# A change to a kernel

A Trainium2 kernel in Tile for eight cores. Each change is traced through the code before it is run; then its result is given, and at the end why.

## The inputs

From the reference program:

~~~python
D_MODEL = 1024
BATCH = 1
SEQ = 256
DEPTH = 2
CHUNK = 64
Q_BLOCK = 128
EPS = 1e-6
NEG_INF = -1e30
GM_WIDTH = 512
GM_GROUPS = 4
GM_CH = GM_WIDTH // GM_GROUPS
GM_SPAN = 128
MLA_HEADS = 4
MLA_Q_RANK = 256
MLA_KV_RANK = 128
MLA_NOPE = 128
MLA_ROPE = 64
MLA_V = 128
ROPE_THETA = 10000.0
DIFF_HEADS = 4
DIFF_HEAD = 64
DIFF_V = 2 * DIFF_HEAD
REL_BUCKETS = 32
REL_MAX_DIST = 128
N_BRANCH = 3
BRANCH_WIDTH = 512
FFN_DENSE = 2816
N_EXPERTS = 8
TOP_K = 2
FFN_EXPERT = 3584
N_DENSE = (DEPTH + 1) // 2
N_MOE = DEPTH // 2
A_COLS = 2 * GM_WIDTH
C_Q_COLS = DIFF_HEADS * 2 * DIFF_HEAD
C_K_COLS = DIFF_HEADS * 2 * DIFF_HEAD
C_V_COLS = DIFF_HEADS * DIFF_V
IN_SIZES = (A_COLS, MLA_Q_RANK, MLA_KV_RANK, MLA_ROPE, C_Q_COLS, C_K_COLS, C_V_COLS)
IN_SPLITS = tuple(int(v) for v in np.cumsum(IN_SIZES)[:-1])
IN_WIDTH = int(sum(IN_SIZES))
kernel_name = 'hybrid_gmlp_mla_diffattn_moe_encoder'
~~~

The reference program's inputs, by name, type and shape, before any split over the cores:

~~~text
x: bfloat16 [1, 256, 1024]
g_mix: bfloat16 [2, 1024]
w_in: bfloat16 [2, 1024, 3008]
gm_ln_g: bfloat16 [2, 512]
gm_ln_b: bfloat16 [2, 512]
gm_w_s: bfloat16 [2, 4, 128, 128]
gm_b_s: bfloat16 [2, 4, 128]
mla_g_cq: bfloat16 [2, 256]
mla_g_ckv: bfloat16 [2, 128]
mla_w_uq: bfloat16 [2, 256, 768]
mla_w_ukv: bfloat16 [2, 128, 1024]
diff_lq1: bfloat16 [2, 64]
diff_lk1: bfloat16 [2, 64]
diff_lq2: bfloat16 [2, 64]
diff_lk2: bfloat16 [2, 64]
diff_g_sub: bfloat16 [2, 128]
rel_bias: bfloat16 [32, 4]
w_gate: bfloat16 [2, 3, 1024, 1024]
b_gate: bfloat16 [2, 3, 1024]
w_branch: bfloat16 [2, 3, 512, 1024]
w_o: bfloat16 [2, 1024, 1024]
g_ffn: bfloat16 [2, 1024]
ffn_w1: bfloat16 [1, 1024, 2816]
ffn_w3: bfloat16 [1, 1024, 2816]
ffn_w2: bfloat16 [1, 2816, 1024]
moe_router: bfloat16 [1, 1024, 8]
moe_w1: bfloat16 [1, 8, 1024, 3584]
moe_w3: bfloat16 [1, 8, 1024, 3584]
moe_w2: bfloat16 [1, 8, 3584, 1024]
g_final: bfloat16 [1024]
~~~

## The kernel

This version passes the check below. Parts that the changes do not touch are left out, as marked.

~~~python
import math
from contextlib import ExitStack
import ml_dtypes
import numpy as np
import concourse.bass as bass
from concourse import mybir
BF = mybir.dt.bfloat16
FH = mybir.dt.float16
F32 = mybir.dt.float32
ALU = mybir.AluOpType
ACTF = mybir.ActivationFunctionType
AX = mybir.AxisListType
ALL = ("core_a", "core_b", "hbm")
HEAD = ("core_a", "core_b")
EPS = 1e-6
NRING = 13
DEPTH = 4
def input_shard_spec():
    return {
        "mla_w_uq": (None, None, HEAD),
        "mla_w_ukv": (None, None, HEAD),
        "gm_w_s": (None, HEAD, None, None),
# ... lines 23 to 30 left out
        "ffn_w3": (None, None, ALL),
        "ffn_w2": (None, ALL, None),
        "moe_w1": (None, ALL, None, None),
        "moe_w3": (None, ALL, None, None),
        "moe_w2": (None, ALL, None, None),
    }
def _consts():
    bf = ml_dtypes.bfloat16
    i = np.arange(128)
    ident = np.eye(128)
    tri = (i[:, None] < i[None, :]).astype(np.float32)
    cm = (i[:, None] // 64 <= i[None, :] // 64).astype(np.float32)
    iota = np.broadcast_to(i[None, :], (128, 128)).astype(np.float32)
    c128 = np.concatenate([ident, tri, cm, iota], 1).astype(bf)
    t = np.arange(256)
    msk = np.where(t[None, :] // 64 <= t[:, None] // 64, 0.0, -1e30).astype(bf)
    rel = np.arange(-255, 256)
    nb, me = 16, 8
    ret = np.where(rel > 0, nb, 0)
    n = np.abs(rel)
    nf = np.maximum(n, 1).astype(np.float32)
    large = me + (np.log(nf / np.float32(me)) / np.float32(math.log(128 / me)) * np.float32(nb - me)).astype(np.int32)
    large = np.minimum(large, nb - 1)
    buck = ret + np.where(n < me, n, large)
    oh = np.zeros((2, 32, 512), np.float32)
    for qb in range(2):
        j = np.arange(383)
        oh[qb][buck[j + 255 - 127 - 128 * qb], j] = 8.0
    oh = oh.reshape(64, 512).astype(bf)
    pos = np.arange(256, dtype=np.float32)
    inv = np.float32(10000.0) ** (-np.arange(0, 64, 2, dtype=np.float32) / np.float32(64))
    ang = pos[:, None] * inv[None, :]
    cos, sin = np.cos(ang).T, np.sin(ang).T
    cosT = np.concatenate([cos, cos], 0)
    sinT = np.concatenate([-sin, sin], 0)
    ropek = np.concatenate([cosT, sinT], 1).astype(np.float16)
    cs = np.concatenate([cosT, sinT], 0)
    ropeq = np.concatenate([cs[:, :128], cs[:, 128:]], 0).astype(np.float16)
    sel = np.zeros((8, 130), np.float32)
    sel[4:6, 0:128] = 1.0 / 128
    sel[0:4, 128] = 1.0 / 256
    sel[4:6, 129] = 1.0 / 128
    return c128, msk, oh, ropek, ropeq, sel
def kernel(tc, ins, outs):
    nc = tc.nc
    V, S, T, G = nc.vector, nc.scalar, nc.tensor, nc.gpsimd
# ... lines 77 to 80 left out
    qoff = qb * 128
    c128_np, msk_np, oh_np, ropek_np, ropeq_np, sel_np = _consts()
    c128_d = nc.inline_tensor(c128_np, name="c128_d")
    msk_d = nc.inline_tensor(msk_np, name="msk_d")
    oh_d = nc.inline_tensor(oh_np, name="oh_d")
    ropek_d = nc.inline_tensor(ropek_np, name="ropek_d")
    ropeq_d = nc.inline_tensor(ropeq_np, name="ropeq_d")
    sel_d = nc.inline_tensor(sel_np, name="sel_d")
    scr_d = nc.dram_tensor("scr_d", [128 * 512 + 512], F32)
    es = ExitStack()
    sb = es.enter_context(tc.sbuf_pool(name="sb", bufs=1))
    ring = es.enter_context(tc.sbuf_pool(name="ring", bufs=NRING))
    pp = es.enter_context(tc.psum_pool(name="pp", bufs=6))
    py = es.enter_context(tc.psum_pool(name="py", bufs=1))
    wk = es.enter_context(tc.sbuf_pool(name="wk", bufs=8))
    def t_(shape, name, dt=FH, tag=None):
        return sb.tile(shape, dt, name=name, tag=tag or name)
    def w_(shape, name, dt=F32):
        n = int(np.prod(shape[1:]))
        big = n * (4 if dt == F32 else 2) > 512
        full = wk.tile([128, 256], F32 if big else FH, name=name, tag="k1" if big else "k5")
        v = full[0:shape[0], :]
        if big and dt != F32:
            v = v.bitcast(dt)
        if not big and dt == F32:
            v = v.bitcast(F32)
        v = v[:, 0:n]
        if len(shape) == 3:
            v = v.rearrange("p (a b) -> p a b", a=shape[1])
        return v
    def slot(name):
        return ring.tile([128, 4096], BF, name=name, tag="r")
    cnt = [0]
    def ps(dt=F32, n=512):
        cnt[0] += 1
        return pp.tile([128, n], dt, name=f"ps{cnt[0]}", tag="p")
    xtok = t_([128, 2, 1024], "xtok", BF, tag="bigA")
    x2d = ins["x"][0]
    xtr = xtok[:]
    nc.sync.dma_start(out=xtok[:, 0, :], in_=x2d[0:128, :])
    nc.scalar.dma_start(out=xtok[:, 1, :], in_=x2d[128:256, :])
    c128 = t_([128, 4, 128], "c128", BF)
    nc.scalar.dma_start(out=c128[:], in_=c128_d[:, :].rearrange("p (a f) -> p a f", a=4))
    ident, tri, cmk, iota = c128[:, 0, :], c128[:, 1, :], c128[:, 2, :], c128[:, 3, :]
    gmr = t_([128, 8], "gmr", BF)
    nc.scalar.dma_start(out=gmr[:], in_=ins["g_mix"][0].rearrange("(p k) -> p k", k=8))
    sel_c = t_([8, 130], "sel_c", F32)
    nc.gpsimd.dma_start(out=sel_c[:], in_=sel_d[:, :])
    vrows = t_([64, 128], "vrows", BF)
    V.memset(vrows[:], 1.0)
    R_CQ, R_CKV, R_GF, R_GM1, R_BG, R_LNG, R_LNB, R_SUB = 0, 8, 12, 14, 15, 21, 23, 25
    SYN = mybir.DependencyInfo(mybir.DependencyClass.Sync, mybir.DependencyReason.DATA)
    order = []
    def big(o, i):
        d = nc.sync.dma_start(out=o, in_=i)
        if len(order) >= DEPTH:
            tc.add_manual_dep(d.ins, order[-DEPTH].ins.name, SYN, reason="pace")
        order.append(d)
        return d
    def vrow(r, n, src, w=128):
        nc.gpsimd.dma_start(out=vrows[r:r + n, 0:w], in_=src)
    Wl = {}
    def load_win(l):
        wlu = t_([128, 8, 128], f"wlu{l}", BF, tag="wlu")
        w = slot(f"win{l}")[:, 0:3584].rearrange("p (k f) -> p k f", k=8)
        Wl["wlu", l], Wl["win", l] = wlu, w
        src = ins["w_in"][l].rearrange("(p k) f -> p k f", k=8)
        c7 = (pid + 1) // 8
        def ld(o, off, n):
            big(o, src[:, :, bass.ds(off, n)])
# ... lines 151 to 157 left out
    def load_mid(l):
# ... lines 159 to 163 left out
        wb = sl[:, 1024:2048].rearrange("p (n k f) -> p n k f", n=2, k=4)
        c = t_([128, 128], f"wsp{l}", BF, tag="wsp")
        d = t_([64, 128], f"bsb{l}", BF, tag="bsb")
        Wl["wuq", l], Wl["wukv", l], Wl["wsp", l], Wl["bsb", l] = a, b, c, d
        Wl["wa", l], Wl["wb", l] = wa, wb
# ... lines 169 to 174 left out
    def dup_mid(l):
        sl, a = Wl["slm", l], Wl["wuq", l]
        G.tensor_copy(a[0:64, :, 192:224], a[0:64, :, 160:192])
        G.tensor_copy(a[0:64, :, 224:256], a[0:64, :, 128:160])
        G.tensor_copy(sl[64:128, 2048:3584], sl[0:64, 2048:3584])
    def dup_a(l):
        sl = Wl["slm", l]
        G.tensor_copy(sl[64:128, 0:1024], sl[0:64, 0:1024])
    def load_b(l):
# ... lines 184 to 196 left out
        for h in range(2):
            big(wo[:, h * 4:h * 4 + 4, :], wos[:, h * 4:h * 4 + 4, :])
    chunks = {}
    fw = {}
    def load_ffn13():
        for nm in ("ffn_w1", "ffn_w3"):
            fw[nm] = slot(nm)[:, 0:2816].rearrange("p (k f) -> p k f", k=8)
        for h in range(0, 8, 2):
            for nm in ("ffn_w1", "ffn_w3"):
                src = ins[nm][0].rearrange("(p k) f -> p k f", k=8)
                big(fw[nm][:, h:h + 2, :], src[:, h:h + 2, :])
    def load_ffn2():
        w = slot("ffn_w2")[:, 0:3072].rearrange("p (k f) -> p k f", k=3)
        fw["ffn_w2"] = w
        for m in range(2):
            big(w[:, m, :], ins["ffn_w2"][0, m * 128:m * 128 + 128])
        big(w[0:96, 2, :], ins["ffn_w2"][0, 256:352, :])
    def q_chunk(j):
        def f13(nm):
            def f():
                w = slot(f"{nm}_{j}")[:].rearrange("p (k f) -> p k f", k=8)
                chunks[nm, j] = w
                src = ins["moe_" + nm][0, 0, :, j * 512:(j + 1) * 512].rearrange("(k p) f -> p k f", p=128)
                for h in range(0, 8, 2):
                    big(w[:, h:h + 2, :], src[:, h:h + 2, :])
            return f
        def f2():
            w = slot(f"w2_{j}")[:].rearrange("p (k f) -> p k f", k=4)
            chunks["w2", j] = w
            src = ins["moe_w2"][0, 0, j * 512:(j + 1) * 512, :].rearrange("(k p) f -> p k f", p=128)
            for h in range(4):
                big(w[:, h:h + 1, :], src[:, h:h + 1, :])
        return [f13("w1"), f13("w3"), f2]
    pend = [load_ffn13, load_ffn2, lambda: load_win(1), lambda: load_mid(1), lambda: load_b(1)]
    for j in range(7):
        pend += q_chunk(j)
    def pump(n):
        for _ in range(n):
            if pend:
                pend.pop(0)()
# ... lines 237 to 258 left out
    latL = t_([128, 8, 256], "latL")
    gsL = t_([128, 8, 4], "gsL", F32)
    aL = t_([128, 8, 256], "aL")
    bL = t_([128, 8, 2, 128], "bL")
    cL = t_([128, 8, 128], "cL")
    mL = t_([128, 8, 256], "mL")
    m2L = t_([128, 8, 256], "m2L")
# ... lines 266 to 269 left out
    NS = 32
    semi = [0]
    with tc.collective(replica_groups=[list(range(8))], shared_outs=[b[:] for b in (xgL, stL, latL, gsL, aL, bL, cL, mL, m2L, ffL, fsL, stL2, lsL)], sems=NS) as cc:
        def send(dst, src, pat="R p f -> S p R f", kind="repeat", **kw):
            s = cc.sems[semi[0]]
            semi[0] += 1
            inc = cc.remote_dma_broadcast_einops(dst, src, remote_sem=s, **{kind: pat}, **kw)
            return s, inc, dst
        def send_pk(dst, src):
            return send(dst, src, "R (j k) f -> S (R j) k f", sizes={"k": 8})
        def send_row(dst, src):
            return send(dst, src, "R p f -> S (R p) f")
        def recv(h):
            cc.wait_inc(h[0], h[1], acquire=[h[2]])
        ms = ExitStack()
        ms.enter_context(tc.manual_schedule())
        S.preload_act_table_set("natural_log_exp_and_others")
        onesb = t_([128, 128], "onesb")
# ... lines 288 to 295 left out
        identh = t_([128, 128], "identh")
        gm0 = t_([128, 8], "gm0", F32)
        V.tensor_copy(gm0[:], gmr[:])
        def rstd(o, i, n):
            p = int(o.shape[0])
            S.activation(o, i, ACTF.Ln, scale=1.0 / n, bias=epst[0:p, :])
            return S.activation(o, o, ACTF.Exp, scale=-0.5)
        def row_stats(dst, x32, name):
            sq = w_([128, 256], name + "q", BF)
            S.activation(sq, x32, ACTF.Square)
            p = ps()
            T.matmul(p[0:1, 0:256], lhsT=onesb[:, 0:1], rhs=sq, start=True, stop=True)
            st = t_([1, 256], name + "s", F32)
            V.tensor_copy(st[:], p[0:1, 0:256])
            return send_row(dst, st[:])
        def rows_r(land, name):
            p = ps()
            T.matmul(p[:, 0:256], lhsT=onesf[0:8, :], rhs=land, start=True, stop=True)
            rb = t_([128, 256], f"rB{name}", F32, tag="rB")
            rstd(rb[:], p[:, 0:256], 1024)
            return rb
        def rows_rt(land, name):
            p = ps()
            for b in range(2):
                T.matmul(p[:, b:b + 1], lhsT=land[:, b * 128:(b + 1) * 128], rhs=onesf[0:8, 0:1], start=True, stop=True)
            rt = t_([128, 2], f"rt{name}", F32, tag="rt")
            rstd(rt[:], p[:, 0:2], 1024)
            return rt
        def sigm(o, x, o2=None):
            S.activation(x, x, ACTF.Exp, scale=-1.0)
            S.activation(x, x, ACTF.Ln, bias=1.0)
            S.activation(o, x, ACTF.Exp, scale=-1.0)
        def gelu_a(x, tmp):
            V.tensor_tensor(tmp, x, x, ALU.mult)
            V.tensor_scalar(tmp, tmp, 0.044715 * 1.5957691216057308, 1.5957691216057308, ALU.mult, ALU.add)
            V.tensor_tensor(tmp, tmp, x, ALU.mult)
            V.tensor_scalar(tmp, tmp, -40.0, None, ALU.max)
            sigm(tmp, tmp)
# ... lines 334 to 361 left out
        def vc(r, n=128):
            return vec[0:n, r:r + 1]
# ... lines 364 to 371 left out
        def prep_bias():
            rbs = t_([32, 128], "rbs", BF)
            V.tensor_copy(rbs[:], rbh[:, bass.ds(hd, 1)].to_broadcast([32, 128]))
            p = ps()
            T.matmul(p[:, 0:512], lhsT=rbs[:], rhs=oh[:], start=True, stop=True)
            tb = t_([128, 512], "tb", F32, tag="j2b")
            S.activation(tb[:], p[:, 0:512], ACTF.Copy)
            nc.gpsimd.dma_start(out=scr_d[0:128 * 512].rearrange("(p f) -> p f", f=512), in_=tb[:])
            bm = t_([128, 256], "bm", F32)
            Wl["bm"] = bm
            nc.gpsimd.dma_start(out=bm[:], in_=scr_d[127:127 + 128 * 511].rearrange("(p f) -> p f", f=511)[:, 0:256])
        def prep_lam():
            lp = w_([128, 4, 64], "lp", F32).rearrange("p (m l) f -> p m l f", m=2)
            ls = t_([128, 2, 2], "ls", F32)
            for m in range(2):
                V.tensor_tensor(lp[:, m], lt[:, 2 * m], lt[:, 2 * m + 1], ALU.mult)
            V.tensor_reduce(ls[:], lp, AX.X, ALU.add)
            S.activation(ls[:], ls[:], ACTF.Exp)
            V.tensor_tensor(nlam[:], ls[:, 1], ls[:, 0], ALU.subtract)
            for l in range(2):
                li = 0.8 - 0.6 * math.exp(-0.3 * l)
                V.tensor_scalar(nlam[:, l:l + 1], nlam[:, l:l + 1], -li, None, ALU.add)
                V.tensor_scalar(gsub[:, l:l + 1], vc(R_SUB + l), 1.0 - li, None, ALU.mult)
        WT, Bc = {}, {}
        def prep_mid(l):
            p = ps(BF, 1024)
            T.transpose(p[:, 0:128], Wl["wsp", l][:], ident)
            wt = t_([128, 128], f"wt{l}", BF, tag="wt")
            V.tensor_tensor(wt[:], p[:, 0:128], cmk, ALU.mult)
            p2 = ps()
            T.matmul(p2[0:64, 0:128], lhsT=onesb[:, 0:64], rhs=wt[:], start=True, stop=True)
            bc = t_([64, 128], f"bc{l}", F32, tag="bc")
            bh = w_([64, 128], f"bh{l}", F32)
            S.activation(bh, Wl["bsb", l][:], ACTF.Copy)
            V.scalar_tensor_tensor(bc[:], p2[0:64, 0:128], lbh[:, l:l + 1], bh, ALU.mult, ALU.add)
            WT[l], Bc[l] = wt, bc
        rB = t_([128, 256], "rB0", F32, tag="rB")
        dg = w_([128, 2, 128], "dg0", F32)
        for b in range(2):
            V.tensor_scalar(dg[:, b, :], identf[:], r_tok[:, b:b + 1], None, ALU.mult)
        V.tensor_copy(identh[:], ident)
        def load_small2():
            for i, nm in enumerate(("diff_lq1", "diff_lk1", "diff_lq2", "diff_lk2")):
                nc.gpsimd.dma_start(out=lt[:, i], in_=ins[nm][:, :].unsqueeze(0).to_broadcast([128, 2, 64]))
            nc.gpsimd.dma_start(out=ropek[:], in_=ropek_d[:, :])
            nc.gpsimd.dma_start(out=ropeq[:], in_=ropeq_d[bass.ds(qoff, 128), :])
            nc.gpsimd.dma_start(out=router[:], in_=ins["moe_router"][0, bass.ds(pid * 128, 128), :])
            nc.gpsimd.dma_start(out=gfin[:], in_=ins["g_final"][bass.ds(pid * 128, 128)].unsqueeze(0).to_broadcast([128, 128]))
        for l in range(2):
            win, wlu = Wl["win", l], Wl["wlu", l]
            xs_ = [xT] if l else [xT, xTl]
            def proj(o, wk_, sl_=slice(0, 256), srcs=None):
                srcs = srcs or xs_
                n = len(srcs) * 8
                i = 0
                for x_ in srcs:
                    for k in range(8):
                        T.matmul(o, lhsT=wk_(k), rhs=x_[:, k, sl_], start=(i == 0), stop=(i == n - 1))
                        i += 1
            if l == 1:
                recv(hS)
                rB = rows_r(fsL[:], "1")
                r_tok = rows_rt(fsL[:], "1")
                recv(hX)
            plu = ps()
            pl, pu = plu[:, 0:256], None
            if l == 0:
                proj(plu[:, 0:256], lambda k: wlu[:, k, :])
                prb = ps()
                T.matmul(prb[:, 0:256], lhsT=onesf[:], rhs=dg.rearrange("p b f -> p (b f)"), start=True, stop=True)
                S.activation(rB[:], prb[:, 0:256], ACTF.Copy)
            else:
                for k in range(8):
                    T.matmul(plu[:, 0:256], lhsT=wlu[:, k, :], rhs=xT[:, k, :], start=(k == 0), stop=False)
            pv = ps()
            pvv = pv[:, 0:384].rearrange("p (b f) -> p b f", b=2)
            def proj_v():
                for b in range(2):
                    n = len(xs_) * 8
                    i = 0
                    for x_ in xs_:
                        for k in range(8):
                            T.matmul(pvv[:, b, :], lhsT=x_[:, k, b * 128:(b + 1) * 128], rhs=win[:, k, 256:448], start=(i == 0), stop=(i == n - 1))
                            i += 1
            if l == 1:
                proj_v()
                recv(hXl)
                for k in range(8):
                    T.matmul(plu[:, 0:256], lhsT=wlu[:, k, :], rhs=m2L[:, k, :], start=False, stop=(k == 7))
            lf = w_([64, 256], f"lf{l}", F32)
            V.tensor_tensor(lf, plu[0:64, 0:256], rB[0:64, :], ALU.mult)
            gl = glat[:, l, bass.ds(pid, 1)]
            lat = t_([128, 256], f"lat{l}")
            S.activation(lat[0:64, :], lf, ACTF.Copy, scale=gl)
            hE0 = send(latL[0:64], lat[0:64, :])
            V.scalar_tensor_tensor(lat[64:128, :], lf, gl, lat[0:64, :], ALU.mult, ALU.subtract)
            hE1 = send(latL[64:128], lat[64:128, :])
            lsq = w_([64, 256], f"lsq{l}", BF)
            S.activation(lsq, lf, ACTF.Square)
            pq2 = ps()
            T.matmul(pq2[0:1, 0:256], lhsT=onesb[0:64, 0:1], rhs=lsq, start=True, stop=True)
            lss = t_([1, 256], f"lss{l}", F32)
            S.activation(lss[:], pq2[0:1, 0:256], ACTF.Copy)
            hLS = send_row(lsL[:], lss[:])
            ur = t_([64, 256], f"ur{l}", F32, tag="ur")
            V.tensor_tensor(ur[:], plu[64:128, 0:256], rB[64:128, :], ALU.mult)
            if l == 0:
                proj_v()
                load_mid(0)
                prep_bias()
                load_b(0)
                load_small2()
                dup_mid(0)
                pump(8)
            pdq = ps()
            proj(pdq[:, 0:128], lambda k: win[:, k, 0:128], bass.ds(qoff, 128))
            pdk = ps()
            proj(pdk[:, 0:256], lambda k: win[:, k, 128:256])
            gx = w_([128, 2, 64], f"gx{l}", F32)
            V.tensor_tensor(gx, pvv[:, :, 0:64], r_tok[:].unsqueeze(2).to_broadcast([128, 2, 64]), ALU.mult)
            dv = t_([128, 2, 128], f"dv{l}", tag="dv")
            for b in range(2):
                S.activation(dv[:, b, :], pvv[:, b, 64:192], ACTF.Copy, scale=r_tok[:, b:b + 1])
            dq = w_([128, 128], f"dq{l}", FH)
            V.tensor_tensor(dq, pdq[:, 0:128], rB[:, bass.ds(qoff, 128)], ALU.mult)
            gt = w_([128, 2, 64], f"gt{l}", F32)
            gelu_a(gx, gt)
            dk = w_([128, 256], f"dk{l}", FH)
            V.tensor_tensor(dk, pdk[:, 0:256], rB[:], ALU.mult)
            if l == 0:
                V.tensor_tensor(BM8[:], Wl["bm"][:], msk[:], ALU.add)
            mx = t_([128, 2], f"mx{l}", F32, tag="mx")
            spv = []
            for m in range(2):
                sp = ps()
                spv.append(sp)
                T.matmul(sp[:, 0:256], lhsT=dq[m * 64:(m + 1) * 64, :], rhs=dk[m * 64:(m + 1) * 64, :], start=True, stop=False)
                T.matmul(sp[:, 0:256], lhsT=ident, rhs=BM8[:], start=False, stop=True)
            for m in range(2):
                V.tensor_reduce(mx[:, m:m + 1], spv[m][:, 0:256], AX.X, ALU.max)
            V.tensor_scalar(mx[:], mx[:], -0.125, None, ALU.mult)
            gv = t_([128, 2, 64], f"gv{l}", F32, tag="gv")
            V.tensor_tensor(gv[:], gt, gx, ALU.mult)
            P = w_([128, 2, 256], f"P{l}", FH)
# ... lines 516 to 526 left out
            V.tensor_tensor(lsum[:, 1:2], lsum[:, 1:2], nlam[:, l:l + 1], ALU.mult)
            aw = w_([128, 256], f"aw{l}", FH)
            aw2 = w_([128, 256], f"aw2{l}", FH)
            V.tensor_scalar(aw2, P[:, 0, :], lsum[:, 0:1], None, ALU.mult)
            V.scalar_tensor_tensor(aw, P[:, 1, :], lsum[:, 1:2], aw2, ALU.mult, ALU.add)
# ... lines 532 to 534 left out
            def gate_mm(n):
                p = ps()
                gps[n] = p
                proj(p[:, 0:256], lambda k: wg[:, n * 8 + k, :])
            def gate_post(n):
                gp = w_([128, 256], f"gp{l}{n}", F32)
                V.tensor_tensor(gp, gps[n][:, 0:256], rB[:], ALU.mult)
                V.tensor_scalar(gp, gp, hbg[:, l * 3 + n:l * 3 + n + 1], -40.0, ALU.add, ALU.max)
                tt = t_([128, 256], f"tg{l}{n}", F32, tag=f"tg{n}")
                sigm(tt[:], gp)
                tg[n] = tt
            tp = ps(FH, 1024)
            for b in range(2):
                T.transpose(tp[:, b * 128:(b + 1) * 128], aw[:, b * 128:(b + 1) * 128], identh[:])
            aT = w_([128, 256], f"aT{l}", FH)
            V.tensor_copy(aT, tp[:, 0:256])
            po = ps()
            for b in range(2):
                T.matmul(po[:, 0:128], lhsT=dv[:, b, :], rhs=aT[:, b * 128:(b + 1) * 128], start=(b == 0), stop=(b == 1))
            sq = w_([128, 128], f"sq{l}", BF)
            S.activation(sq, po[:, 0:128], ACTF.Square)
            pn = ps()
            T.matmul(pn[:, 0:128], lhsT=onesb[:], rhs=sq, start=True, stop=True)
            recv(hE0)
            recv(hE1)
            wuq, wukv = Wl["wuq", l], Wl["wukv", l]
            k1 = w_([64, 256], f"k1{l}", FH)
            k2 = w_([64, 256], f"k2{l}", FH)
            V.tensor_tensor(k1, latL[0:64, 6, :], ropek[:, 0:256], ALU.mult)
            V.tensor_tensor(k2, latL[0:64, 7, :], ropek[:, 256:512], ALU.mult)
            kr = w_([128, 256], f"kr{l}", FH)
            V.tensor_tensor(kr[0:64, :], k1, k2, ALU.add)
            V.tensor_tensor(kr[64:128, :], k1, k2, ALU.add)
            pq = ps()
            for k in range(4):
                T.matmul(pq[:, 0:128], lhsT=wuq[:, k, 0:128], rhs=latL[:, k, bass.ds(qoff, 128)], start=(k == 0), stop=(k == 3))
            for k in range(4):
                T.matmul(pq[:, 128:256], lhsT=wuq[:, k, 128:256], rhs=latL[:, k, bass.ds(qoff, 128)], start=(k == 0), stop=(k == 3))
# ... lines 573 to 628 left out
            for b in range(2):
                T.transpose(tp[:, b * 128:(b + 1) * 128], Pn[:, b * 128:(b + 1) * 128], identh[:])
            g2 = t_([128, 2], f"g2{l}", F32, tag="g2")
            V.tensor_tensor(g2[:], gr[:, 0:2], gr[:, 0:2], ALU.mult)
            mT = w_([128, 256], f"mT{l}", FH)
            V.tensor_copy(mT, tp[:, 0:256])
            V.tensor_tensor(g2[:], gr[:, 2:4], g2[:], ALU.subtract)
# ... lines 636 to 641 left out
            bS = t_([128, 2, 128], f"bS{l}")
            S.activation(bS[:, 0, :], po[:, 0:128], ACTF.Copy)
            V.tensor_tensor(bS[:, 1, :], po[:, 0:128], bS[:, 0, :], ALU.subtract)
            hB = send(bL[:].rearrange("p r a f -> p r (a f)"), bS[:].rearrange("p a f -> p (a f)"))
            vf = w_([128, 2, 64], f"vf{l}", F32)
            vh = w_([128, 4, 64], f"vh{l}", FH)
            for b in range(2):
                V.tensor_scalar(vf[:, b, :], gv[:, b, :], gr[:, b:b + 1], g2[:, b:b + 1], ALU.subtract, ALU.mult)
            S.activation(vh[:, 0:2, :], vf, ACTF.Copy)
            V.tensor_tensor(vh[:, 2:4, :], vf, vh[:, 0:2, :], ALU.subtract)
            ut = t_([64, 256], f"ut{l}", F32, tag="ut")
# ... lines 653 to 665 left out
            aS = t_([128, 256], f"aS{l}")
            S.activation(aS[0:64, :], am, ACTF.Copy)
            V.tensor_tensor(aS[64:128, :], am, aS[0:64, :], ALU.subtract)
            hA = send(aL[:], aS[:])
            gate_post(1)
            gate_post(0)
            if l == 0:
                tpx = ps()
                for b in range(2):
                    T.matmul(tpx[:, b * 128:(b + 1) * 128], lhsT=xtok[:, b, bass.ds(pid * 128, 128)], rhs=ident, start=True, stop=True)
                V.tensor_copy(xo[:], tpx[:, 0:256])
            recv(hC)
            pc = ps()
            for h in range(4):
                T.matmul(pc[:, 0:256], lhsT=wb[:, 1, h, :], rhs=cL[:, 2 * h:2 * h + 2, :].rearrange("p r f -> p (r f)"), start=(h == 0), stop=(h == 3))
            mc = w_([128, 256], f"mc{l}", F32)
            V.tensor_tensor(mc, tg[2][:], pc[:, 0:256], ALU.mult)
            recv(hB)
            pb = ps()
            for i in range(8):
                h, hl = i % 4, i // 4
                T.matmul(pb[:, 0:256].rearrange("p (r f) -> p r f", r=2), lhsT=wb[:, 0, h, :], rhs=bL[:, 2 * h:2 * h + 2, hl, :], start=(i == 0), stop=(i == 7))
            mb = w_([128, 256], f"mb{l}", F32)
            V.tensor_tensor(mb, tg[1][:], pb[:, 0:256], ALU.mult)
            V.tensor_tensor(mc, mc, mb, ALU.add)
            recv(hA)
            pa = ps()
            for r in range(8):
                T.matmul(pa[:, 0:256], lhsT=wa[:, r, :], rhs=aL[:, r, :], start=(r == 0), stop=(r == 7))
            mb2 = w_([128, 256], f"mb2{l}", F32)
            V.tensor_tensor(mb2, tg[0][:], pa[:, 0:256], ALU.mult)
            mS = t_([128, 256], f"mS{l}")
            if l == 0:
                V.tensor_tensor(mc, mc, mb2, ALU.add)
                S.activation(mS[:], mc, ACTF.Copy)
                hM = send_pk(mL[:], mS[:])
                mSl = t_([128, 256], "mSl")
                V.tensor_tensor(mSl[:], mc, mS[:], ALU.subtract)
                hMl = send_pk(m2L[:], mSl[:])
            else:
                V.tensor_tensor(mS[:], mc, mb2, ALU.add)
                hM = send_pk(mL[:], mS[:])
            if l == 0:
                pump(2)
            recv(hM)
            pw = ps()
            for k in range(8):
                T.matmul(pw[:, 0:256], lhsT=wo[:, k, :], rhs=mL[:, k, :], start=(k == 0), stop=(l == 1 and k == 7))
            if l == 0:
                recv(hMl)
                for k in range(8):
                    T.matmul(pw[:, 0:256], lhsT=wo[:, k, :], rhs=m2L[:, k, :], start=False, stop=(k == 7))
            xo1 = t_([128, 256], f"xoa{l}", F32)
            V.tensor_tensor(xo1[:], pw[:, 0:256], xo[:], ALU.add)
            if l == 0:
                xg = t_([128, 256], "xgS0")
                V.tensor_scalar(xg[:], xo1[:], vc(R_GF), None, ALU.mult)
                hS = row_stats(fsL[:], xo1[:], "stx0")
                hX = send_pk(xgL[:], xg[:])
                V.tensor_scalar(rg[:], router[:], vc(R_GF + 1), None, ALU.mult)
                w1, w3, w2 = fw["ffn_w1"], fw["ffn_w3"], fw["ffn_w2"]
                acts = []
                pfs = []
                recv(hS)
                rBf = rows_r(fsL[:], "f")
                S.preload_act_table_set("exp_and_others")
                recv(hX)
                for m in range(3):
                    mw = 128 if m < 2 else 96
                    p = ps()
                    for k in range(8):
                        T.matmul(p[0:mw, 0:256], lhsT=w1[:, k, m * 128:m * 128 + mw], rhs=xgL[:, k, :], start=(k == 0), stop=(k == 7))
                    for k in range(8):
                        T.matmul(p[0:mw, 256:512], lhsT=w3[:, k, m * 128:m * 128 + mw], rhs=xgL[:, k, :], start=(k == 0), stop=(k == 7))
                    a1 = w_([128, 256], f"fa{m}", F32)
                    V.tensor_tensor(a1[0:mw], p[0:mw, 0:256], rBf[0:mw], ALU.mult)
                    th = w_([128, 256], f"fth{m}", F32)
                    S.activation(th[0:mw], a1[0:mw], ACTF.Tanh, scale=0.5)
                    V.scalar_tensor_tensor(a1[0:mw], th[0:mw], 1.0, a1[0:mw], ALU.add, ALU.mult)
                    ac = t_([128, 256], f"fac{m}")
                    V.tensor_tensor(ac[0:mw], a1[0:mw], p[0:mw, 256:512], ALU.mult)
                    acts.append((ac, mw))
                S.preload_act_table_set("natural_log_exp_and_others")
                yS = t_([128, 8, 256], "yS", tag="bigA")
                for o in range(8):
                    p = ps()
                    for m in range(3):
                        ac, mw = acts[m]
                        T.matmul(p[:, 0:256], lhsT=w2[0:mw, m, o * 128:(o + 1) * 128], rhs=ac[0:mw], start=(m == 0), stop=(m == 2))
                    if o % 2:
                        S.activation(yS[:, o, :], p[:, 0:256], ACTF.Copy)
                    else:
                        V.tensor_copy(yS[:, o, :], p[:, 0:256])
                hY = send(ffL[:], yS[:], "R p S f -> S p R f", "rearrange")
                pump(4)
                dup_mid(1)
                dup_a(1)
                prep_mid(1)
                recv(hY)
                p = ps()
                for r in range(8):
                    T.matmul(p[:, 0:256], lhsT=ident, rhs=ffL[:, r, :], start=(r == 0), stop=(r == 7))
                xo2 = t_([128, 256], "xo2", F32)
                V.scalar_tensor_tensor(xo2[:], p[:, 0:256], 0.5, rBf[:], ALU.mult, ALU.mult)
                V.tensor_tensor(xo2[:], xo2[:], xo1[:], ALU.add)
                xg = t_([128, 256], "xgS1")
                V.tensor_scalar(xg[:], xo2[:], vc(R_GM1), None, ALU.mult)
                hS = row_stats(fsL[:], xo2[:], "stx1")
                hX = send_pk(xgL[:], xg[:])
                xgl = t_([128, 256], "xgSl")
                V.scalar_tensor_tensor(xgl[:], xo2[:], vc(R_GM1), xg[:], ALU.mult, ALU.subtract)
                hXl = send_pk(m2L[:], xgl[:])
                xT = xgL
                xo = xo2
# ... lines 780 to 784 left out
        xgt = t_([128, 256], "xgS2")
        S.activation(xgt[:], p[:, 0:256], ACTF.Copy)
        hX = send(aL[:], xgt[:])
        sqx = w_([128, 256], "sqx", F32)
        S.activation(sqx, xo1[:], ACTF.Square)
        p = ps()
        for b in range(2):
            T.matmul(p[:, b * 9:b * 9 + 8], lhsT=xo1[:, b * 128:(b + 1) * 128], rhs=rg[:], start=True, stop=True)
            T.matmul(p[:, b * 9 + 8:b * 9 + 9], lhsT=sqx[:, b * 128:(b + 1) * 128], rhs=onesf[:, 0:1], start=True, stop=True)
        st = t_([128, 18], "stS2", F32)
        V.tensor_copy(st[:], p[:, 0:18])
        hS = send(stL[:], st[:])
        pump(3)
        recv(hS)
        lg = t_([128, 2, 9], "lg", F32)
        V.tensor_reduce(lg[:].rearrange("p b f -> p (b f)"), stL[:].rearrange("p r f -> p f r"), AX.X, ALU.add)
        rm = t_([128, 2], "rm", F32)
        rstd(rm[:], lg[:, :, 8], 1024)
        lx = t_([128, 2, 8], "lx", F32)
        V.tensor_tensor(lx[:], lg[:, :, 0:8], rm[:].unsqueeze(2).to_broadcast([128, 2, 8]), ALU.mult)
        top = t_([128, 2, 8], "top", F32)
        for b in range(2):
            V.max(top[:, b, :], lx[:, b, :])
        own = t_([128, 2], "own", F32)
        V.tensor_copy(own[:], lx[:, :, bass.ds(pid, 1)].rearrange("p b o -> p (b o)"))
        sel = t_([128, 2], "sel", F32)
        V.tensor_tensor(sel[:], own[:], top[:, :, 1], ALU.is_ge)
        selb = t_([128, 2], "selb")
        V.tensor_copy(selb[:], sel[:])
        pr = ps()
        T.matmul(pr[:, 0:1], lhsT=tri, rhs=selb[:, 0:1], start=True, stop=True)
        T.matmul(pr[:, 1:2], lhsT=tri, rhs=selb[:, 1:2], start=True, stop=False)
        T.matmul(pr[:, 1:2], lhsT=onesb[:], rhs=selb[:, 0:1], start=False, stop=True)
        ge = t_([128, 2, 2], "ge", F32)
        V.tensor_tensor(ge[:, 0, :], own[:], top[:, :, 0], ALU.subtract)
        V.tensor_tensor(ge[:, 1, :], top[:, :, 1], top[:, :, 0], ALU.subtract)
        V.tensor_scalar(ge[:, 0, :], ge[:, 0, :], 0.0, None, ALU.min)
        S.activation(ge[:], ge[:], ACTF.Exp)
        V.tensor_scalar(ge[:, 1, :], ge[:, 1, :], 1.0, None, ALU.add)
        V.reciprocal(ge[:, 1, :], ge[:, 1, :])
        gate = t_([128, 2], "gate", F32)
        V.tensor_tensor(gate[:], ge[:, 0, :], ge[:, 1, :], ALU.mult)
        V.scalar_tensor_tensor(gate[:], gate[:], 0.5, sel[:], ALU.mult, ALU.mult)
        rs_ = t_([128, 2], "rs_", F32)
        V.tensor_tensor(rs_[:], rm[:], sel[:], ALU.mult)
        pos = t_([128, 2], "pos", F32)
        V.tensor_copy(pos[:], pr[:, 0:2])
        Pr = t_([128, 2, 128], "Pr")
        Pg = t_([128, 2, 128], "Pg")
        for b in range(2):
            V.tensor_scalar(Pr[:, b, :], iota, pos[:, b:b + 1], rs_[:, b:b + 1], ALU.is_equal, ALU.mult)
        recv(hX)
        S.preload_act_table_set("exp_and_others")
        hT = t_([128, 8, 128], "hT", tag="j2a")
        for h in range(2):
            p = ps()
            for k4 in range(4):
                for b in range(2):
                    T.matmul(p[:, k4 * 128:(k4 + 1) * 128], lhsT=aL[:, h * 4 + k4, b * 128:(b + 1) * 128], rhs=Pr[:, b, :], start=(b == 0), stop=(b == 1))
            (V.tensor_copy(hT[:, 0:4, :].rearrange("p k f -> p (k f)"), p[:]) if h == 0 else
             S.activation(hT[:, 4:8, :].rearrange("p k f -> p (k f)"), p[:], ACTF.Copy))
        for b in range(2):
            V.tensor_scalar(Pg[:, b, :], iota, pos[:, b:b + 1], gate[:, b:b + 1], ALU.is_equal, ALU.mult)
        p = ps(FH, 1024)
        for b in range(2):
            T.transpose(p[:, b * 128:(b + 1) * 128], Pg[:, b, :], identh[:])
        PgT = t_([128, 256], "PgT")
        V.tensor_copy(PgT[:], p[:, 0:256])
        mth = t_([128, 2, 512], "mth", F32, tag="xT0")
        yps = py.tile([128, 1024], F32, name="yps", tag="y")
        for j in range(7):
            w1, w3, w2 = chunks["w1", j], chunks["w3", j], chunks["w2", j]
            pa_, pb_ = ps(), ps()
            for m in range(4):
                for k in range(8):
                    T.matmul(pa_[:, m * 128:(m + 1) * 128], lhsT=w1[:, k, m * 128:(m + 1) * 128], rhs=hT[:, k, :], start=(k == 0), stop=(k == 7))
            for m in range(4):
                for k in range(8):
                    T.matmul(pb_[:, m * 128:(m + 1) * 128], lhsT=w3[:, k, m * 128:(m + 1) * 128], rhs=hT[:, k, :], start=(k == 0), stop=(k == 7))
            th = mth[:, j % 2, :]
            S.activation(th, pa_[:], ACTF.Tanh, scale=0.5)
            V.scalar_tensor_tensor(th, th, 1.0, pa_[:], ALU.add, ALU.mult)
            ac = t_([128, 512], f"mac{j}", tag=f"mac{j % 2}")
            V.tensor_tensor(ac[:], th, pb_[:], ALU.mult)
            for m in range(4):
                for n in range(2):
                    T.matmul(yps[:, n * 512:(n + 1) * 512], lhsT=ac[:, m * 128:(m + 1) * 128], rhs=w2[:, m, n * 512:(n + 1) * 512],
                             start=(j == 0 and m == 0), stop=(j == 6 and m == 3))
            pump(3)
        S.preload_act_table_set("natural_log_exp_and_others")
        ysb = t_([128, 1024], "ysb", tag="j2b")
        V.tensor_copy(ysb[:, 0:512], yps[:, 0:512])
        S.activation(ysb[:, 512:1024], yps[:, 512:1024], ACTF.Copy)
        yd = t_([128, 2, 1024], "yd", tag="bigA")
        for n in range(2):
            for b in range(2):
                p = ps()
                T.matmul(p[:], lhsT=PgT[:, b * 128:(b + 1) * 128], rhs=ysb[:, n * 512:(n + 1) * 512], start=True, stop=True)
                if b:
                    S.activation(yd[:, b, n * 512:(n + 1) * 512], p[:], ACTF.Copy)
                else:
                    V.tensor_copy(yd[:, b, n * 512:(n + 1) * 512], p[:])
        hY = send(ffL[:].rearrange("p r (b f) -> p r b f", b=2), yd[:].rearrange("p b (s f) -> p b s f", s=8), "R p b S f -> S p R b f", "rearrange")
        recv(hY)
        p = ps()
        for b in range(2):
            T.matmul(p[:, b * 128:(b + 1) * 128], lhsT=xo1[:, b * 128:(b + 1) * 128], rhs=identf[:], start=True, stop=False)
            for r in range(8):
                T.matmul(p[:, b * 128:(b + 1) * 128], lhsT=ident, rhs=ffL[:, r, b * 128:(b + 1) * 128], start=False, stop=(r == 7))
        yo = w_([128, 2, 128], "yo", F32)
        fs = t_([128, 2], "fs", F32)
# ... lines 896 to 898 left out
        V.tensor_tensor(fo[:].rearrange("p (b f) -> p b f", b=2), p[:, 0:256].rearrange("p (b f) -> p b f", b=2), gfin[:].unsqueeze(1).to_broadcast([128, 2, 128]), ALU.mult)
        hS = send(stL2[:], fs[:])
        hO = send(xgL[:], fo[:])
        recv(hS)
        rf = t_([128, 2], "rf", F32)
        V.tensor_reduce(rf[:], stL2[:].rearrange("p r f -> p f r"), AX.X, ALU.add)
        rstd(rf[:], rf[:], 1024)
        recv(hO)
        osb = t_([128, 2, 8, 128], "osb", BF, tag="bigA")
        for b in range(2):
            V.tensor_scalar(osb[:, b], xgL[:, :, b * 128:(b + 1) * 128], rf[:, b:b + 1], None, ALU.mult)
        ms.close()
    nc.sync.dma_start(out=out[0, 0:128, :], in_=osb[:, 0].rearrange("p k f -> p (k f)"))
    nc.scalar.dma_start(out=out[0, 128:256, :], in_=osb[:, 1].rearrange("p k f -> p (k f)"))
    es.close()
~~~

## The check

Each version is built for the chip and then run in the instruction-level simulator with its race detector on. The run must end, and the outputs must be finite and agree with the reference within bounds. A version can fail by a data race, a semaphore race, a deadlock, NaN or inf, wrong values, a read of memory that it has not written, or a refusal by the build. The simulator fills memory that was never written with NaN and refuses most reads of bytes that still belong to an earlier tile. Tile gives a tile its slot at its first write; tiles of one tag take their slots in the order in which the code first writes them, while other ready work may be reordered; a deadlock over slots is found when the kernel is built.

## Change 1, to the kernel above

~~~diff
--- before.py
+++ after.py
@@ -40,7 +40,7 @@
     ident = np.eye(128)
     tri = (i[:, None] < i[None, :]).astype(np.float32)
     cm = (i[:, None] // 64 <= i[None, :] // 64).astype(np.float32)
-    iota = np.broadcast_to(i[None, :], (128, 128)).astype(np.float32)
+    iota = np.broadcast_to(np.arange(256)[None, :], (128, 256)).astype(np.float32)
     c128 = np.concatenate([ident, tri, cm, iota], 1).astype(bf)
     t = np.arange(256)
     msk = np.where(t[None, :] // 64 <= t[:, None] // 64, 0.0, -1e30).astype(bf)
@@ -90,9 +90,9 @@
     es = ExitStack()
     sb = es.enter_context(tc.sbuf_pool(name="sb", bufs=1))
     ring = es.enter_context(tc.sbuf_pool(name="ring", bufs=NRING))
-    pp = es.enter_context(tc.psum_pool(name="pp", bufs=6))
-    py = es.enter_context(tc.psum_pool(name="py", bufs=1))
     wk = es.enter_context(tc.sbuf_pool(name="wk", bufs=8))
+    eps_ = ExitStack()
+    pool = {"p": eps_.enter_context(tc.psum_pool(name="pp", bufs=8))}
     def t_(shape, name, dt=FH, tag=None):
         return sb.tile(shape, dt, name=name, tag=tag or name)
     def w_(shape, name, dt=F32):
@@ -113,15 +113,19 @@
     cnt = [0]
     def ps(dt=F32, n=512):
         cnt[0] += 1
-        return pp.tile([128, n], dt, name=f"ps{cnt[0]}", tag="p")
+        if "f" in pool:
+            t = pool["f"][cnt[0] % 4][:]
+            return t if dt == F32 else t.bitcast(dt)
+        return pool["p"].tile([128, n], dt, name=f"ps{cnt[0]}", tag="p")
     xtok = t_([128, 2, 1024], "xtok", BF, tag="bigA")
     x2d = ins["x"][0]
     xtr = xtok[:]
     nc.sync.dma_start(out=xtok[:, 0, :], in_=x2d[0:128, :])
     nc.scalar.dma_start(out=xtok[:, 1, :], in_=x2d[128:256, :])
-    c128 = t_([128, 4, 128], "c128", BF)
-    nc.scalar.dma_start(out=c128[:], in_=c128_d[:, :].rearrange("p (a f) -> p a f", a=4))
-    ident, tri, cmk, iota = c128[:, 0, :], c128[:, 1, :], c128[:, 2, :], c128[:, 3, :]
+    c128 = t_([128, 5, 128], "c128", BF)
+    nc.scalar.dma_start(out=c128[:], in_=c128_d[:, :].rearrange("p (a f) -> p a f", a=5))
+    ident, tri, cmk = c128[:, 0, :], c128[:, 1, :], c128[:, 2, :]
+    iota = c128[:, 3:5, :].rearrange("p a f -> p (a f)")
     gmr = t_([128, 8], "gmr", BF)
     nc.scalar.dma_start(out=gmr[:], in_=ins["g_mix"][0].rearrange("(p k) -> p k", k=8))
     sel_c = t_([8, 130], "sel_c", F32)
@@ -487,6 +491,7 @@
             proj(pdq[:, 0:128], lambda k: win[:, k, 0:128], bass.ds(qoff, 128))
             pdk = ps()
             proj(pdk[:, 0:256], lambda k: win[:, k, 128:256])
+            pump(2 - l)
             gx = w_([128, 2, 64], f"gx{l}", F32)
             V.tensor_tensor(gx, pvv[:, :, 0:64], r_tok[:].unsqueeze(2).to_broadcast([128, 2, 64]), ALU.mult)
             dv = t_([128, 2, 128], f"dv{l}", tag="dv")
@@ -705,8 +710,6 @@
             else:
                 V.tensor_tensor(mS[:], mc, mb2, ALU.add)
                 hM = send_pk(mL[:], mS[:])
-            if l == 0:
-                pump(2)
             recv(hM)
             pw = ps()
             for k in range(8):
@@ -715,6 +718,7 @@
                 recv(hMl)
                 for k in range(8):
                     T.matmul(pw[:, 0:256], lhsT=wo[:, k, :], rhs=m2L[:, k, :], start=False, stop=(k == 7))
+            pump(2)
             xo1 = t_([128, 256], f"xoa{l}", F32)
             V.tensor_tensor(xo1[:], pw[:, 0:256], xo[:], ALU.add)
             if l == 0:
@@ -757,7 +761,7 @@
                     else:
                         V.tensor_copy(yS[:, o, :], p[:, 0:256])
                 hY = send(ffL[:], yS[:], "R p S f -> S p R f", "rearrange")
-                pump(4)
+                pump(3)
                 dup_mid(1)
                 dup_a(1)
                 prep_mid(1)
@@ -794,7 +798,14 @@
         st = t_([128, 18], "stS2", F32)
         V.tensor_copy(st[:], p[:, 0:18])
         hS = send(stL[:], st[:])
-        pump(3)
+        G.memset(mL[:], 0.0)
+        eps_.close()
+        es2 = ExitStack()
+        pool["p"] = es2.enter_context(tc.psum_pool(name="pp2", bufs=1))
+        py = es2.enter_context(tc.psum_pool(name="py", bufs=1))
+        pool["f"] = [pool["p"].tile([128, 512], F32, name=f"pf{i}", tag=f"pf{i}") for i in range(4)]
+        for t in pool["f"]:
+            V.memset(t[:], 0.0)
         recv(hS)
         lg = t_([128, 2, 9], "lg", F32)
         V.tensor_reduce(lg[:].rearrange("p b f -> p (b f)"), stL[:].rearrange("p r f -> p f r"), AX.X, ALU.add)
@@ -812,74 +823,120 @@
         selb = t_([128, 2], "selb")
         V.tensor_copy(selb[:], sel[:])
         pr = ps()
+        for b in range(2):
+            T.matmul(pr[:, 2:3], lhsT=onesb[:], rhs=selb[:, b:b + 1], start=(b == 0), stop=(b == 1))
         T.matmul(pr[:, 0:1], lhsT=tri, rhs=selb[:, 0:1], start=True, stop=True)
         T.matmul(pr[:, 1:2], lhsT=tri, rhs=selb[:, 1:2], start=True, stop=False)
         T.matmul(pr[:, 1:2], lhsT=onesb[:], rhs=selb[:, 0:1], start=False, stop=True)
+        n32 = t_([1, 1], "n32", mybir.dt.int32)
+        V.tensor_scalar(n32[:], pr[0:1, 2:3], 1.0, None, ALU.max)
+        pos = t_([128, 2], "pos", F32)
+        V.tensor_copy(pos[:], pr[:, 0:2])
+        rs_ = t_([128, 2], "rs_", F32)
+        V.tensor_tensor(rs_[:], rm[:], sel[:], ALU.mult)
+        Pr = cL[:].rearrange("p r f -> p (r f)").bitcast(BF)[:, 0:512].rearrange("p (b f) -> p b f", b=2)
+        Pg = cL[:].rearrange("p r f -> p (r f)")[:, 512:1024].rearrange("p (b f) -> p b f", b=2)
+        for b in range(2):
+            V.tensor_scalar(Pr[:, b, :], iota, pos[:, b:b + 1], rs_[:, b:b + 1], ALU.is_equal, ALU.mult)
+        def load_n(eng):
+            return eng.value_load(n32[0:1, 0:1], min_val=1, max_val=256)
+        n_pe, n_ac, n_dv = load_n(T), load_n(S), load_n(V)
+        s_pe, s_ac, s_dv = T.shape_register(0), S.shape_register(0), V.shape_register(0)
+        T.move_shape([s_pe], [[(1, n_pe)]])
+        S.move_shape([s_ac], [[(1, n_ac), (256, 2)]])
+        V.move_shape([s_dv], [[(1, n_dv), (256, 2)]])
+        S.preload_act_table_set("exp_and_others")
         ge = t_([128, 2, 2], "ge", F32)
         V.tensor_tensor(ge[:, 0, :], own[:], top[:, :, 0], ALU.subtract)
         V.tensor_tensor(ge[:, 1, :], top[:, :, 1], top[:, :, 0], ALU.subtract)
         V.tensor_scalar(ge[:, 0, :], ge[:, 0, :], 0.0, None, ALU.min)
+        recv(hX)
+        hT = m2L[:].bitcast(BF)
+        for h in range(4):
+            p = ps()
+            for k2 in range(2):
+                for b in range(2):
+                    T.matmul(p[:, k2 * 256:(k2 + 1) * 256].shape_from_register(s_pe), lhsT=aL[:, h * 2 + k2, b * 128:(b + 1) * 128],
+                             rhs=Pr[:, b, :].shape_from_register(s_pe), start=(b == 0), stop=(b == 1))
+            o_, i_ = hT[:, h * 2:h * 2 + 2, :], p[:, 0:512].rearrange("p (k f) -> p k f", k=2)
+            if h % 2:
+                S.activation(o_.shape_from_register(s_ac), i_.shape_from_register(s_ac), ACTF.Copy)
+            else:
+                V.tensor_copy(o_.shape_from_register(s_dv), i_.shape_from_register(s_dv))
         S.activation(ge[:], ge[:], ACTF.Exp)
         V.tensor_scalar(ge[:, 1, :], ge[:, 1, :], 1.0, None, ALU.add)
         V.reciprocal(ge[:, 1, :], ge[:, 1, :])
         gate = t_([128, 2], "gate", F32)
         V.tensor_tensor(gate[:], ge[:, 0, :], ge[:, 1, :], ALU.mult)
         V.scalar_tensor_tensor(gate[:], gate[:], 0.5, sel[:], ALU.mult, ALU.mult)
-        rs_ = t_([128, 2], "rs_", F32)
-        V.tensor_tensor(rs_[:], rm[:], sel[:], ALU.mult)
-        pos = t_([128, 2], "pos", F32)
-        V.tensor_copy(pos[:], pr[:, 0:2])
-        Pr = t_([128, 2, 128], "Pr")
-        Pg = t_([128, 2, 128], "Pg")
-        for b in range(2):
-            V.tensor_scalar(Pr[:, b, :], iota, pos[:, b:b + 1], rs_[:, b:b + 1], ALU.is_equal, ALU.mult)
-        recv(hX)
-        S.preload_act_table_set("exp_and_others")
-        hT = t_([128, 8, 128], "hT", tag="j2a")
-        for h in range(2):
-            p = ps()
-            for k4 in range(4):
+        PgT = t_([128, 2, 256], "PgT")
+        def scatter_prep():
+            for b in range(2):
+                V.tensor_scalar(Pg[:, b, :], iota, pos[:, b:b + 1], gate[:, b:b + 1], ALU.is_equal, ALU.mult)
+            p = ps(FH, 1024)
+            for t in range(2):
                 for b in range(2):
-                    T.matmul(p[:, k4 * 128:(k4 + 1) * 128], lhsT=aL[:, h * 4 + k4, b * 128:(b + 1) * 128], rhs=Pr[:, b, :], start=(b == 0), stop=(b == 1))
-            (V.tensor_copy(hT[:, 0:4, :].rearrange("p k f -> p (k f)"), p[:]) if h == 0 else
-             S.activation(hT[:, 4:8, :].rearrange("p k f -> p (k f)"), p[:], ACTF.Copy))
-        for b in range(2):
-            V.tensor_scalar(Pg[:, b, :], iota, pos[:, b:b + 1], gate[:, b:b + 1], ALU.is_equal, ALU.mult)
-        p = ps(FH, 1024)
-        for b in range(2):
-            T.transpose(p[:, b * 128:(b + 1) * 128], Pg[:, b, :], identh[:])
-        PgT = t_([128, 256], "PgT")
-        V.tensor_copy(PgT[:], p[:, 0:256])
-        mth = t_([128, 2, 512], "mth", F32, tag="xT0")
-        yps = py.tile([128, 1024], F32, name="yps", tag="y")
-        for j in range(7):
-            w1, w3, w2 = chunks["w1", j], chunks["w3", j], chunks["w2", j]
+                    T.transpose(p[:, t * 256 + b * 128:t * 256 + b * 128 + 128], Pg[:, b, t * 128:(t + 1) * 128], identh[:])
+            V.tensor_copy(PgT[:].rearrange("p t f -> p (t f)"), p[:, 0:512])
+        mth = bL[:].rearrange("p r a f -> p (r a f)").bitcast(F32).rearrange("p (a f) -> p a f", a=2)
+        macs = latL[:].rearrange("p r f -> p (r f)").bitcast(BF).rearrange("p (a m f) -> p a m f", a=4, m=2)
+        yT = py.tile([128, 8, 256], F32, name="yT", tag="y")
+        yTs = mL
+        def up(j, h):
+            w1, w3 = chunks["w1", j], chunks["w3", j]
             pa_, pb_ = ps(), ps()
-            for m in range(4):
-                for k in range(8):
-                    T.matmul(pa_[:, m * 128:(m + 1) * 128], lhsT=w1[:, k, m * 128:(m + 1) * 128], rhs=hT[:, k, :], start=(k == 0), stop=(k == 7))
-            for m in range(4):
-                for k in range(8):
-                    T.matmul(pb_[:, m * 128:(m + 1) * 128], lhsT=w3[:, k, m * 128:(m + 1) * 128], rhs=hT[:, k, :], start=(k == 0), stop=(k == 7))
-            th = mth[:, j % 2, :]
+            for p, w in ((pa_, w1), (pb_, w3)):
+                for m in range(2):
+                    for k in range(8):
+                        T.matmul(p[:, m * 256:(m + 1) * 256].shape_from_register(s_pe), lhsT=w[:, k, (h * 2 + m) * 128:(h * 2 + m + 1) * 128],
+                                 rhs=hT[:, k, :].shape_from_register(s_pe), start=(k == 0), stop=(k == 7))
+            th = mth[:, h, :]
             S.activation(th, pa_[:], ACTF.Tanh, scale=0.5)
             V.scalar_tensor_tensor(th, th, 1.0, pa_[:], ALU.add, ALU.mult)
-            ac = t_([128, 512], f"mac{j}", tag=f"mac{j % 2}")
-            V.tensor_tensor(ac[:], th, pb_[:], ALU.mult)
-            for m in range(4):
-                for n in range(2):
-                    T.matmul(yps[:, n * 512:(n + 1) * 512], lhsT=ac[:, m * 128:(m + 1) * 128], rhs=w2[:, m, n * 512:(n + 1) * 512],
-                             start=(j == 0 and m == 0), stop=(j == 6 and m == 3))
+            ac = macs[:, (j % 2) * 2 + h]
+            V.tensor_tensor(ac.rearrange("p m f -> p (m f)"), th, pb_[:], ALU.mult)
+        def down(j, o, h):
+            w2 = chunks["w2", j]
+            for m in range(2):
+                T.matmul(yT[:, o, :].shape_from_register(s_pe), lhsT=w2[:, h * 2 + m, o * 128:(o + 1) * 128],
+                         rhs=macs[:, (j % 2) * 2 + h, m, :].shape_from_register(s_pe),
+                         start=(j == 0 and h == 0 and m == 0 and o % 2 == 0), stop=(j == 6 and h == 1 and m == 1), skip_group_check=True)
+        for j in range(7):
+            up(j, 0)
+            if j:
+                for o in range(8):
+                    down(j - 1, o, 0)
+            up(j, 1)
+            if j:
+                for o in range(8):
+                    down(j - 1, o, 1)
+            if j == 0:
+                scatter_prep()
             pump(3)
+        for o in range(8):
+            down(6, o, 0)
+        for q in range(4):
+            for o in (2 * q, 2 * q + 1):
+                down(6, o, 1)
+            o_, i_ = yTs[:, 2 * q:2 * q + 2, :], yT[:, 2 * q:2 * q + 2, :]
+            if q % 2:
+                S.activation(o_.shape_from_register(s_ac), i_.shape_from_register(s_ac), ACTF.Copy)
+            else:
+                V.tensor_copy(o_.shape_from_register(s_dv), i_.shape_from_register(s_dv))
+        ysb = t_([128, 2, 1024], "ysb", tag="j4")
+        for t in range(2):
+            p = ps(FH, 1024)
+            for o in range(8):
+                T.transpose(p[:, o * 128:(o + 1) * 128], yTs[:, o, t * 128:(t + 1) * 128], identh[:])
+            V.tensor_copy(ysb[:, t, 0:512], p[:, 0:512])
+            S.activation(ysb[:, t, 512:1024], p[:, 512:1024], ACTF.Copy)
         S.preload_act_table_set("natural_log_exp_and_others")
-        ysb = t_([128, 1024], "ysb", tag="j2b")
-        V.tensor_copy(ysb[:, 0:512], yps[:, 0:512])
-        S.activation(ysb[:, 512:1024], yps[:, 512:1024], ACTF.Copy)
         yd = t_([128, 2, 1024], "yd", tag="bigA")
         for n in range(2):
             for b in range(2):
                 p = ps()
-                T.matmul(p[:], lhsT=PgT[:, b * 128:(b + 1) * 128], rhs=ysb[:, n * 512:(n + 1) * 512], start=True, stop=True)
+                for t in range(2):
+                    T.matmul(p[:], lhsT=PgT[:, t, b * 128:(b + 1) * 128], rhs=ysb[:, t, n * 512:(n + 1) * 512], start=(t == 0), stop=(t == 1))
                 if b:
                     S.activation(yd[:, b, n * 512:(n + 1) * 512], p[:], ACTF.Copy)
                 else:
@@ -908,6 +965,7 @@
         for b in range(2):
             V.tensor_scalar(osb[:, b], xgL[:, :, b * 128:(b + 1) * 128], rf[:, b:b + 1], None, ALU.mult)
         ms.close()
+    es2.close()
     nc.sync.dma_start(out=out[0, 0:128, :], in_=osb[:, 0].rearrange("p k f -> p (k f)"))
     nc.scalar.dma_start(out=out[0, 128:256, :], in_=osb[:, 1].rearrange("p k f -> p (k f)"))
     es.close()
~~~

### Trace

**Step 1. The diff, hunk by hunk.**
- `iota`: 128 columns become 256; `c128` is `[128, 5, 128]` BF (+256 bytes per partition).
- Pools: `pp` grows from 6 to 8 banks and gets its own stack `eps_`; `py` opens later.
- `ps()`: once `pool["f"]` exists it returns one of four fixed banks by `cnt % 4`, bitcast for FH.
- Pumps: `pump(2 - l)` after `pdk`; `pump(2)` moves behind `pw` and runs for both layers; 4 becomes 3 after the FFN; the tail's `pump(3)` goes.
- Tail: `G.memset(mL)`, pool swap, four zeroed banks.
- Expert: count `n32`, registers on T, S and V, Pr/Pg in `cL`, `hT` in `m2L`, `mth` in `bL`, `macs` in `latL`, `yTs` in `mL`; delayed `down`; `ysb` under tag "j4".
- End: `es2.close()`.

**Step 2. Constants.** `ident`, `tri`, `cm` and `iota` give 128·3 + 256 = 640 columns, matching `a=5`. Integers up to 255 are exact in bf16, so `is_equal` against fp32 `pos` is exact. With 256 slots no routed token is dropped.

**Step 3. PSUM space.** Eight 2 KiB banks fill the 16 KiB. After `eps_.close()`, pp2 holds 4 tags × 1 bank and `yT`, 8·256·4 = 8192 bytes, holds 4 banks: 8 again. Is an old `pp` tile read after the close? The last one printed, feeding `st`, is copied before the close, and `xo1`, `xgt` and `sqx` live in SBUF. Nothing printed reads an old bank later.

**Step 4. Who writes the unfilled columns?** `up` reads all 512 columns of `pa_` and `pb_`, but matmuls write only n of each 256. `V.memset(t[:], 0.0)` wrote each bank, so no byte is NaN. Could stale contents become NaN? Gather results are finite. `scatter_prep` leaves fp16 pairs of gates of at most 0.5; the high half of such a word is at most 0x3800, a small finite fp32. Activations and products stay finite, and columns past n in `macs` are not read: `down` uses `s_pe` on its operand.

`yTs` is read over all 256 columns by the transposes; `G.memset(mL[:], 0.0)` fills the rest. GpSimd writes SBUF here, which is legal.

**Step 5. Reused landing buffers.** Can a remote write still land in them? Layer 1's `recv(hC)`, `recv(hB)`, `recv(hM)`, `recv(hE0)`, `recv(hE1)` and `recv(hXl)` precede the reuse, and the printed tail sends only to `aL`, `stL`, `ffL`, `stL2` and `xgL`.

Sizes: `bL` is 2048 fp16 = 1024 fp32 = 2×512. `latL` is 2048 = 4·2·256. `cL` is 1024: Pr 0..511, Pg 512..1023. `m2L` is 8×256. All fit, without overlap. Local readers before these writes are ordered by Tile's access history.

**Step 6. Registers.** `n32` comes from `pr[0:1, 2:3]`, the selected total from two all-ones matmuls, clamped to at least 1. Three engines load it before `move_shape`. S and V use `[(1, n), (256, 2)]`: the views of `hT`, `p`, `yTs` and `yT` each step 256 elements between two rows, with step 1 inside. T uses a single dim of n on output and moving operand alike. The Trainium skill does not describe these builder calls; the argument shapes agree with one another.

**Step 7. Accumulation flags.** In `down`, bank q holds o = 2q and 2q+1. At j=0, h=0, m=0 the even o has start, clearing the bank's bits; m=1 adds. The odd o then starts without start, on clear bits, so it overwrites. Later trips add. The PSUM page of the Trainium skill states that `first_mm` clears the whole bank and that clear bits cause an overwrite. In `up`, m=0 completes k=0..7 before m=1's start; clearing bits leaves data. `pr`'s column groups are likewise sequential.

**Step 8. Data layout.** `PgT[:, t, b*128:]` holds slots by tokens, copied from `t * 256 + b * 128`. `ysb[:, t, o*128:]` is the transpose of feature block o at slots t. The last matmul sums t=0 and t=1. This is the intended scatter. The bf16 `Pr`, `hT` and `macs` lose mantissa against fp16, but the weights are bf16 too. Mixed fp16/bf16 operands already occur with `wo` and `mL`.

**Step 9. Ring order before the expert.** `load_win`, `load_mid` and `load_b` are partly left out; the visible views, 3584, 3584 and probably 3072+1024, suggest one slot each. Sequence: win0 1, mid0 2, b0 3, ffn 4–6, win1 7, mid1 8, b1 9, chunks c0.. from 10.
- `pump(8)` reaches 12.
- `pump(2)` at `pdk` writes 13 and 14; 14 needs win0, whose last printed use is `pdk`.
- `pump(2)` after `pw`: 15 and 16 need mid0 and b0, already used.
- `pump(3)`: 17–19 need the three FFN tiles, finished.
- Layer 1: 20 needs win1; 21 and 22 need mid1 and b1, finished by `pw`.

**Step 10. Ring order inside the loop.** At j=0, `pump(3)` writes c13, c14 and c15. c15 needs a third freed slot: after c0 and c1 the next tile finished is c3, which is `w1_1`, and `up(1, 1)` reads it last at j=1, later in the code. Is this a cycle? c15 is part of `w1_5`, needed at j=5. The downs of chunk 0 need `w2_0`, `macs` and chunk 1's ups, loaded as c3 and c4. Only later weight loads and the output store sit behind c15 on `nc.sync` among the printed instructions, and `pace` points to earlier loads. So SP waits while PE moves on. At j=1, c18 needs a slot that `up(2, 1)` frees at j=2: same shape. j=3 asks for nothing more. No data cycle exists; a strict global order under `manual_schedule` would make one, and the rules given let other ready work pass.

**Step 11. Engines on one bank, and `macs` reuse.** The final `ysb` copies read one bank from V and S; Tile serializes a same-bank pair. `yT` reads of bank q run while PE writes bank q+1. `macs` index `(j % 2) * 2 + h` is rewritten at j+2; `down(j)` ran at j+1.

**Step 12. Tables and space.** Exp for `ge` and Tanh both sit in `exp_and_others`; the Ln set returns before `rstd`. `ysb` may add 4 KiB under "j4", while the `mac` tiles, Pr and Pg free about 3 KiB. Whether "j4" has an earlier owner is not printed, so no total forms.

**Step 13. Weighing.** No certain fault emerged. The riskiest access is the first write of c15 in a slot freed only at j=1, closed by the ups and downs of j=1 needing only loaded chunks. The remaining doubts are slot order under manual scheduling, then space. A pass is forecast.

Verdict before the run: it passes the check (chance of passing: 66 in 100).

### Result

The version passed the check.

## Why change 1 passed

A near version read memory that it had not written, or went out of bounds:

~~~text
concourse.bass_interp.WorkerFailure: Worker process crashed during simulation: 1 (exit code 1), 2 (exit code 1), 3 (exit code 1), 4 (exit code 1), 5 (exit code 1), 6 (exit code 1), 7 (exit code 1), 8 (exit code 1)
Worker 1 raised RuntimeError: Attempt to read data for psum tensor ps87_1498 (id: 88) accessed memory that's potentially conflicting with
- ps8_266 (line 116, id: 8)
- ps79_1338 (line 116, id: 79)
~~~

From that version to this one:

~~~diff
--- before.py
+++ after.py
@@ -114,4 +114,7 @@
     def ps(dt=F32, n=512):
         cnt[0] += 1
+        if "f" in pool:
+            t = pool["f"][cnt[0] % 4][:]
+            return t if dt == F32 else t.bitcast(dt)
         return pool["p"].tile([128, n], dt, name=f"ps{cnt[0]}", tag="p")
     xtok = t_([128, 2, 1024], "xtok", BF, tag="bigA")
@@ -797,4 +800,11 @@
         hS = send(stL[:], st[:])
         G.memset(mL[:], 0.0)
+        eps_.close()
+        es2 = ExitStack()
+        pool["p"] = es2.enter_context(tc.psum_pool(name="pp2", bufs=1))
+        py = es2.enter_context(tc.psum_pool(name="py", bufs=1))
+        pool["f"] = [pool["p"].tile([128, 512], F32, name=f"pf{i}", tag=f"pf{i}") for i in range(4)]
+        for t in pool["f"]:
+            V.memset(t[:], 0.0)
         recv(hS)
         lg = t_([128, 2, 9], "lg", F32)
@@ -841,8 +851,4 @@
         V.tensor_tensor(ge[:, 1, :], top[:, :, 1], top[:, :, 0], ALU.subtract)
         V.tensor_scalar(ge[:, 0, :], ge[:, 0, :], 0.0, None, ALU.min)
-        eps_.close()
-        es2 = ExitStack()
-        pool["p"] = es2.enter_context(tc.psum_pool(name="pp2", bufs=4))
-        py = es2.enter_context(tc.psum_pool(name="py", bufs=1))
         recv(hX)
         hT = m2L[:].bitcast(BF)
@@ -853,5 +859,5 @@
                     T.matmul(p[:, k2 * 256:(k2 + 1) * 256].shape_from_register(s_pe), lhsT=aL[:, h * 2 + k2, b * 128:(b + 1) * 128],
                              rhs=Pr[:, b, :].shape_from_register(s_pe), start=(b == 0), stop=(b == 1))
-            o_, i_ = hT[:, h * 2:h * 2 + 2, :], p[:].rearrange("p (k f) -> p k f", k=2)
+            o_, i_ = hT[:, h * 2:h * 2 + 2, :], p[:, 0:512].rearrange("p (k f) -> p k f", k=2)
             if h % 2:
                 S.activation(o_.shape_from_register(s_ac), i_.shape_from_register(s_ac), ACTF.Copy)
~~~

Each of four banks is filled to the routed count n in each 256-column half: `p[:, m * 256:(m + 1) * 256].shape_from_register(s_pe)`. Yet `S.activation(th, pa_[:], ACTF.Tanh, scale=0.5)` and the product with `pb_[:]` read all 512 columns.

In this version the banks are four lasting tiles, each written in full by `V.memset(t[:], 0.0)`. `t = pool["f"][cnt[0] % 4][:]` hands those same tiles out again, so columns past n always hold bytes of the tile being read. Leftovers there are finite, and later reads of `macs` stop at n.

The near version lacked both. `ps()` took a new tile of tag "p" each time, and `pp2` opened with `bufs=4` and no memset. Its message says that a read of `ps87` touched memory still conflicting with `ps8` and `ps79`, both allocated by `ps()`. The message names no instruction, but its ids place the read: `ps79` has id 79 and `ps87` id 88, so one PSUM tile not made by `ps()`, which can only be `yT`, was made between them. At most eight `ps()` tiles after `yT`, `ps87` belongs to `up` or `scatter_prep`, and `scatter_prep` reads only columns that it wrote, so the reader is one of the full-width reads of `pa_` or `pb_` in `up`. The deciding rule is the checker's, stated with the check and shown by the message: most reads of bytes that a tile has not written are refused while those bytes belong to an earlier tile.

`G.memset(mL[:], 0.0)`, which covers the same gap in `yTs`, stood in both versions.

On a chip. No chip run of this version is shown, and a pass in the simulator leaves that open.

The trace in hindsight. Step 4 decided it: it asked who writes the unfilled columns and closed on the bank memset. It argued about NaN and did not name the earlier tile's ownership, which is what the near version's message reports.

The recount agrees: 12 ring slots after `pump(8)`, 22 before the expert loop, and c15 as `w1_5`.

The pass settles for the checker the slot-order doubt of steps 10 and 13 and the space doubt of step 12. Step 9 guessed at the slots of `load_mid` and `load_b`; step 12 rested on an unseen owner of "j4". Step 13 called c15 the riskiest access, while the near version failed on the banks of step 4.

To carry over. When a change makes matmul outputs register-sized but leaves later reads full-sized, check that the very tile being read was written in full once and that it, not a fresh tile of the same tag, is handed out on each reuse.
